# A change to a kernel

A Trainium2 kernel in raw Bass. Each change is traced through the code before it is run; then its result is given, and at the end why.

## The inputs

From the reference program:

~~~python
D_MODEL = 2048
BATCH = 1
SEQ = 256
DEPTH = 2
DEC_BATCH = 1
DEC_SEQ = 64
PAST_LEN = 512
CHUNK = 64
QBLOCK = 128
HEAD_DIM = 64
MIX_WIDTH = D_MODEL
GROUP_WIDTH = MIX_WIDTH // 4
A_HEADS = GROUP_WIDTH // HEAD_DIM
A_KV_HEADS = 2
A_WINDOW = 128
A_WIN_CHUNKS = A_WINDOW // CHUNK
B_HEADS = 4
B_QK_DIM = 64
B_V_DIM = GROUP_WIDTH // B_HEADS
C_HEADS = 8
C_Q_RANK = 384
C_KV_RANK = 128
C_NOPE = 64
C_ROPE = 32
C_V_DIM = GROUP_WIDTH // C_HEADS
ROPE_THETA = 10000.0
D_HEADS = 8
D_HEAD_DIM = GROUP_WIDTH // D_HEADS
D_FF = 4 * D_MODEL
PLE_DIM = 256
NORM_EPS = 1e-6
NEG = -1e30
IN_SPLITS = (A_HEADS * HEAD_DIM, A_KV_HEADS * HEAD_DIM, A_KV_HEADS * HEAD_DIM,
             B_HEADS * 2 * B_QK_DIM, B_HEADS * 2 * B_QK_DIM, B_HEADS * B_V_DIM,
             C_Q_RANK, C_KV_RANK, C_ROPE,
             D_HEADS * D_HEAD_DIM, D_HEADS * D_HEAD_DIM, D_HEADS * D_HEAD_DIM, D_HEADS)
IN_WIDTH = sum(IN_SPLITS)
kernel_name = 'hybrid_stream_encoder_step'
~~~

The reference program's inputs, by name, type and shape:

~~~text
x_prompt: float32 [1, 256, 2048]
x_sample: float32 [1, 64, 2048]
p_prompt: float32 [2, 1, 256, 256]
p_sample: float32 [2, 1, 64, 256]
cache_a_k: float32 [2, 1, 128, 2, 64]
cache_a_v: float32 [2, 1, 128, 2, 64]
cache_b_k: float32 [2, 1, 512, 4, 2, 64]
cache_b_v: float32 [2, 1, 512, 4, 128]
cache_c_kv: float32 [2, 1, 512, 128]
cache_c_krope: float32 [2, 1, 512, 32]
cache_d_k: float32 [2, 1, 512, 8, 64]
cache_d_v: float32 [2, 1, 512, 8, 64]
cache_d_logf: float32 [2, 1, 512, 8]
g_mix: float32 [2, 2048]
w_in: float32 [2, 2048, 4392]
a_gq: float32 [2, 64]
a_gk: float32 [2, 64]
a_sinks: float32 [2, 8]
b_gq: float32 [2, 64]
b_gk: float32 [2, 64]
b_lq1: float32 [2, 64]
b_lk1: float32 [2, 64]
b_lq2: float32 [2, 64]
b_lk2: float32 [2, 64]
b_gout: float32 [2, 128]
c_gcq: float32 [2, 384]
c_wq_up: float32 [2, 384, 768]
c_gckv: float32 [2, 128]
c_wkv_up: float32 [2, 128, 1024]
c_gqn: float32 [2, 64]
c_gkn: float32 [2, 64]
c_gqr: float32 [2, 32]
c_gkr: float32 [2, 32]
d_gq: float32 [2, 64]
d_gk: float32 [2, 64]
d_bf: float32 [2, 8]
w_out: float32 [2, 2048, 2048]
g_mlp: float32 [2, 2048]
w_up: float32 [2, 2048, 8192]
w_down: float32 [2, 8192, 2048]
g_ple: float32 [2, 2048]
w_ple: float32 [2, 256, 2048]
w_ple_gate: float32 [2, 2048, 2048]
~~~

## The kernel

This version passes the check below. Parts that the changes do not touch are left out, as marked.

~~~python
import concourse.bass as bass
from concourse import mybir
from contextlib import ExitStack
DM, SEQ, DSEQ, PAST, DEPTH = 2048, 256, 64, 512, 2
TOK = SEQ + DSEQ
CHUNK, WINDOW = 64, 128
HD = 64
ROPE, CQR, CKVR = 32, 384, 128
FF, PLE = 8192, 256
EPS = 1e-6
NEG = -1e30
KB = DM // 128
# ... lines 13 to 19 stand in the diff
T_ID, T_TRI, T_NDA, T_NDB, T_MC, T_MD, T_NDS, T_COS, T_SIN, T_END = (
    0, 128, 256, 512, 768, 896, 1024, 1600, 1648, 1696)
VECS = [("a_gq", HD), ("a_gk", HD), ("b_gq", HD), ("b_gk", HD), ("d_gq", HD), ("d_gk", HD), ("c_gcq", CQR),
        ("c_gckv", CKVR), ("c_gkr", ROPE), ("c_gqn", HD), ("c_gqr", ROPE), ("c_gkn", HD), ("b_gout", 128),
        ("a_sinks", 8), ("d_bf", 8), ("b_lq1", HD), ("b_lk1", HD), ("b_lq2", HD), ("b_lk2", HD), ("lam_init", 2)]
# ... lines 25 to 30 left out
MAPS = 4
def items_of(group):
    return [((0, 1), 0, 128), ((2, 3), 128, 128)] if group == "B" else [((m,), m * HD, HD) for m in range(MAPS)]
# ... lines 34 to 36 left out
def build(nc, I, O):
# ... lines 38 to 41 left out
    with ctx:
        f32r = mybir.dt.float32r
        top = [nc.sbuf_base + (-nc.sbuf_base) % 64]
        def sb(name, shape, dtype=f32, at=None):
            words = 1
            for n in shape[1:]:
                words *= n
            if at is None:
                at = top[0]
                top[0] += 4 * (words + (-words) % 8)
            return nc.alloc_sbuf_tensor_at(name, shape, dtype, offset=at)
        def sem(name):
            return ctx.enter_context(nc.semaphore(name))
        x = sb("x", [128, KB, TOK])
        at = top[0]
        xg = sb("xg", [128, KB * TOK + 64])
        xhi = sb("xhi", [128, KB, TOK], f32r, at)
        at = top[0]
        hid = sb("hid", [128, KB, TOK])
        hhi = sb("hhi", [128, KB, TOK], f32r, at)
        ring = sb("ring", [128, RING, 1024])
        table = sb("table", [128, T_END])
        vec = sb("vec", [128, VW])
        gains = sb("gains", [128, 3, KB])
# ... lines 66 to 72 stand in the diff
        flog = sb("flog", [128, 7, 8])
        fcum = sb("fcum", [128, 7, 8])
        fsm = sb("fsm", [128, 8, 24])
        mx = sb("mx", [128, N_MAPS, 3])
# ... lines 77 to 88 left out
        at = top[0]
        proj_ac = sb("proj_ac", [128, 3, 768], at=at)
# ... lines 91 to 95 left out
        cqT = sb("cqT", [128, 3 * TOK + 64])
# ... lines 97 to 109 left out
        at = top[0]
# ... lines 111 to 115 left out
        ps = ctx.enter_context(nc.psum_tensor("ps", [128, 8, 512], f32))
# ... lines 117 to 123 left out
        def v(name):
            w = dict(VECS)[name]
            return vec[:, VOFF[name]:VOFF[name] + w]
        raw_loaded = [sem(f"raw_loaded{i}") for i in range(RING)]
        unit_used = sem("unit_used")
# ... lines 129 to 143 left out
        proj_full = sem("proj_full")
        proj_copied = sem("proj_copied")
# ... lines 146 to 154 left out
        fz_ready = sem("fz_ready")
        fz_act = sem("fz_act")
        flog_ready = sem("flog_ready")
# ... lines 158 to 181 left out
        proj_free = sem("proj_free")
# ... lines 183 to 187 left out
        y_copied = sem("y_copied")
        pad_cleared = sem("pad_cleared")
        cleared = sem("cleared")
        pe_passed = sem("pe_passed")
# ... lines 192 to 200 stand in the diff
        SLOPE_A = [2.0 ** -(h + 1) for h in range(8)]
# ... lines 202 to 219 stand in the diff
        AT = {}
        STREAM = [(no, u) for no, u, t in pieces("A") if t == 0]
        for _g, _next in ("AB", "BC", "CD"):
            _todo = pieces(_next)
# ... lines 224 to 230 stand in the diff
            assert not _todo
            if _g == "B":
                STREAM += [("out0", i) for i in range(KB // 2)]
        STREAM += [("out1", i) for i in range(KB)]
        OUT_AT = {}
        for _round, _jobs in enumerate(((3,), (6, 7))):
            _n = 0
            for _j in _jobs:
                for _place, _w in OUT_FILL[_j].items():
                    OUT_AT[_j, _place] = [(_round, _n + i) for i in range(_w)]
                    _n += _w
            assert _n == KB
        assert len(STREAM) == TAIL0
        POS = {unit: i for i, unit in enumerate(STREAM)}
        def out_bank(b):
            return 5 + b % 3
        def chunk_bank(no):
            return 0 if no == 1 else 5
        NORM = {n: i for i, n in enumerate(["A", "B", "O2", "O3", "C", "L4", "L5", "D"])}
# ... lines 250 to 316 left out
        def _(sp):
            def load(l, q4, u, dst_cols, src, tail=False):
                s = u % RING
                if tail:
                    sp.wait_ge(lo_ready, l * TAIL + 4 * q4 + u + 1 - TAIL0 - RING)
                else:
                    sp.wait_ge(unit_used, l * UNITS + 4 * q4 + u + 1)
                dst = ring[:, s, 0:dst_cols]
                if len(src.shape) == 3:
                    dst = dst.rearrange("p (a n) -> p a n", a=src.shape[1])
                sp.dma_start(dst, src).then_inc(raw_loaded[s], 16)
            def chunk(l, q4, w, rows, cols, ncol, kb):
                for u in range(KB // kb):
                    src = w[l, bass.ds(rows + u * kb * 128, kb * 128), bass.ds(cols, ncol)]
                    load(l, q4, u, kb * ncol, src.rearrange("(a p) n -> p a n", p=128), True)
            for tile in range(2):
                sp.dma_start(hid[:, :, :].rearrange("p a b -> p (a b)")[:, tile * DM:(tile + 1) * DM],
                             I["x_prompt"][0, tile * 128:(tile + 1) * 128, :]).then_inc(x_loaded, 16)
            sp.dma_start(arena[0:DSEQ, 0:DM], I["x_sample"][0, :, :]).then_inc(x_loaded, 16)
# ... lines 336 to 346 stand in the diff
                        load(l, i // RING, i % RING, (k1 - k0) * n,
# ... lines 348 to 357 stand in the diff
                    for u in range(2):
                        n, k = 2 * c + u, OUT_K[1][1] + 2 * u
                        load(l, (TAIL0 + n) // RING, n % RING, 1024,
                             I["w_out"][l, k * 128:(k + 2) * 128, 512 * c:512 * (c + 1)].rearrange("(a p) n -> p a n", p=128),
# ... lines 362 to 375 stand in the diff
                             hid[:, :, :].rearrange("p a b -> p (a b)")[:, tile * DM:(tile + 1) * DM]).then_inc(x_loaded, 16)
            sp.wait_ge(y_copied, 12)
            sp.dma_start(O["y_sample"][0, :, :], arena[0:DSEQ, 0:DM]).then_inc(x_loaded, 16)
            sp.wait_ge(x_loaded, 96)
# ... lines 380 to 382 left out
        def _(pool):
            def hold(s, value):
                pool.wait_ge(s, value)
                pool.sem_inc(pool_passed, 1)
            pool.dma_start(table[:, :], I["table"]).then_inc(table_loaded, 16)
            pool.sem_inc(proj_free, 1)
            for t, val in ((ones[:, :], 1.0), (eps[:, :], EPS), (xg[:, KB * TOK:], 0.0),
                           (acc[:, TOK:], 0.0), (mx[:, :, :], 0.0), (flog[:, :, :], 0.0)):
                nc.gpsimd.memset(t, val)
            nc.gpsimd.memset(sums[:, :, :], 1.0).then_inc(cleared, 1)
            with pool.Fori(0, DEPTH) as l:
                hold(job_out, l * 8 + 1)
                with nc.allow_non_contiguous_dma("feature-major gains"):
                    pool.dma_start(gains[:, 0, :], I["g_mix"][l, :].rearrange("(a p) -> p a", p=128)).then_inc(mix_loaded, 16)
# ... lines 397 to 401 left out
                with nc.allow_non_contiguous_dma("feature-major gains"):
                    for i, name in enumerate(("g_mlp", "g_ple")):
                        pool.dma_start(gains[:, 1 + i, :], I[name][l, :].rearrange("(a p) -> p a", p=128)).then_inc(vec_loaded, 16)
                pool.dma_start(flog[:, 0:4, :], I["cache_d_logf"][l, 0, :, :].rearrange("(t p) h -> p t h", p=128))\
                    .then_inc(fc_loaded, 16)
                def loads(j):
# ... lines 408 to 410 left out
                    if g == "A":
                        pool.dma_start(kcache[:, 3, 0:HD], I["cache_a_k"][l, 0, :, hh, :]).then_inc(kc_loaded, 16)
# ... lines 413 to 416 left out
                    elif hh == 0:
                        pool.dma_start(kcache[:, :, 0:CKVR], I["cache_c_kv"][l, 0].rearrange("(t p) d -> p t d", p=128))\
                            .then_inc(kc_loaded, 16)
                        pool.dma_start(kcache[:, :, CKVR:CKVR + ROPE],
                                       I["cache_c_krope"][l, 0].rearrange("(t p) d -> p t d", p=128)).then_inc(kc_loaded, 16)
                    hold(job_out, l * 8 + j + 1)
                    if g == "A":
                        pool.dma_start(vtok[:, 3, 0:HD], I["cache_a_v"][l, 0, :, hh, :]).then_inc(vc_loaded, 16)
# ... lines 425 to 435 left out
                def stored_group(n):
                    pool.wait_ge(stored, 16 * (l * N_STORED + STORED[n]))
                    pool.sem_inc(proj_free, 1)
# ... lines 439 to 469 left out
                pool.dma_start(otmp[:, 0:2, :], I["p_prompt"][l, 0].rearrange("(t p) n -> p t n", p=128)).then_inc(ple_loaded, 16)
                pool.dma_start(otmp[0:DSEQ, 2, :], I["p_sample"][l, 0]).then_inc(ple_loaded, 16)
# ... lines 472 to 481 left out
        def _(pe):
            mm = nc.tensor.matmul
            def hold(s, value):
                pe.wait_ge(s, value)
                pe.sem_inc(pe_passed, 1)
            def unit(l, n):
                hold(raw_loaded[n % RING], 16 * (l * SLOT + n // RING + 1))
                return ring[:, n % RING, :]
            def tail_unit(l, q4, u):
                hold(lo_ready, l * TAIL + 4 * q4 + u + 1 - TAIL0)
                return [w[:, u % RING, :].rearrange("p (a n) -> p a n", a=UK) for w in (whi, wlo)]
# ... lines 493 to 497 left out
            def gemm_chunk(l, q4, half, chunk_no, src, before_unit=None, before_last=None, units=KB // UK, first=0):
                nk = UK
                hold(half_free, l * CHUNKS + chunk_no + 1)
                for u in range(units):
                    w = tail_unit(l, q4, first + u)
                    if before_unit:
                        before_unit(u)
                    for m in range(4):
                        if m == 3 and u == 0 and before_last:
                            before_last()
                        for k in range(nk):
                            last = product(ps[:, 4 * half + m, 0:TOK], w, k, m, src(u * nk + k),
                                           u == 0 and k == 0, u == units - 1 and k == nk - 1)
                        if u == units - 1 and m < 3:
                            last.then_inc(bank_full, 1)
                    last.then_inc(unit_used, 1)
            def x_block(k):
                return xhi[:, k, :], xlo[:, k, :]
            def hid_block(k):
# ... lines 517 to 524 left out
            def rms_feature(l, p, half):
                hold(acc_ready, l * 3 + p + 1)
                mm(ps[:, 4 * half + 3, 0:TOK], ones[:, :], acc[:, 0:TOK], start=True, stop=True).then_inc(rms_summed, 1)
            def w_in_piece(l, no, u, t):
                _, units, nk, ncol, _ = CHUNK_AT[no]
                if (u, t) == (0, 0) and no == WIN["D"][0][0]:
                    hold(wout_added, l * 2 * KB + KB)
                elif (u, t) == (0, 0) and no > 1:
                    hold(proj_copied, l * N_WIN + (1 if no == 2 else no))
                if t == 0:
                    unit(l, POS[no, u])
# ... lines 536 to 556 stand in the diff
                per_unit = (2, 1)[r]
                at = POS[f"out{r}", b // per_unit]
                if b % per_unit == 0:
                    unit(l, at)
                w = ring[:, at % RING, :].rearrange("p (a n) -> p a n", a=k1 - k0)
                c = b % per_unit * 128
                for k in range(k0, k1):
                    last = mm(ps[:, out_bank(b), 0:TOK], w[:, k - k0, c:c + 128], hid[:, k, :], start=(k == k0), stop=(k == k1 - 1))
                last.then_inc(unit_used if b % per_unit == per_unit - 1 else wout_full, 1)
            def fill(l, j, place):
                for no, u, t in AT.get((j, place), []):
                    w_in_piece(l, no, u, t)
                for r, b in OUT_AT.get((j, place), []):
                    w_out_block(l, r, b)
            def tr(out, in_):
                return nc.tensor.transpose(out, in_, ident[0:in_.shape[0], 0:in_.shape[0]])
            def prep(l, j):
                g = GROUPS[j] if j != "lat" else None
                for i, (what, m) in enumerate(PREP[j]):
# ... lines 576 to 579 left out
                    if what in ("q", "cq", "kn", "ckvn"):
                        src = {"q": lambda t: query_src(j, m, t), "kn": lambda t: new_key_src(j, m, t),
                               "cq": lambda t: proj_ac[:, t, m * 128:(m + 1) * 128],
                               "ckvn": lambda t: proj_ac[:, t, CQR:CQR + CKVR]}[what]
                        w = src(0).shape[1]
# ... lines 585 to 589 left out
                    else:
                        for t in range(3 if g == "A" else 0, 4):
                            src = kcache[:, t, 0:CKVR] if what == "ckvc" else cached_key_src(j, m, t)
                            last = tr(ps[0:src.shape[1], b, t * 128:(t + 1) * 128], src)
                        last.then_inc(prep_full, 1)
            def latents(l, j):
                hh = j - 4
                hold(pad_cleared, l + 1)
                a, d = prep_waits(l, "lat", len(PREP["lat"]))
                hold(prep_copied[0], a)
# ... lines 600 to 616 stand in the diff
                        hold(lat_copied[1], l * 12 + 6 * hh + i - 1)
                    if i == 5:
                        hold(lat_copied[0], l * 8 + 4 * hh + 1)
                    if i == 6:
                        hold(lat_copied[1], l * 12 + 6 * hh + 4)
                    last = mm(ps[:, lat_bank(i), :], ckvT[:, off:off + 128], wk, start=True, stop=True)
                    if i < 6:
                        last.then_inc(lat_full, 1)
                last.then_inc(unit_used, 1)
            def score_map(l, q):
# ... lines 627 to 630 left out
                if g == "B" and m == 2:
                    hold(probs_ready, l * N_MAPS + q - 1)
                kk = kT[0:K, km, :]
                n0 = min(ns, 512)
                qs = qT[0:K, m, 256:TOK]
                mm(S[0:DSEQ, 0:n0], qs, kk[:, k0:k0 + n0], start=True, stop=True)
# ... lines 637 to 711 left out
            for k in range(KB):
# ... lines 713 to 716 left out
                tr(ps[:, k % 8, 256:TOK], arena[0:DSEQ, k * 128:(k + 1) * 128]).then_inc(x_full, 1)
            pe.sem_inc(unit_used, RING)
            with pe.Fori(0, DEPTH) as l:
                hold(half_free, l * CHUNKS + 2)
                for no, u, t in pieces("A"):
                    w_in_piece(l, no, u, t)
                    if (no, u, t) == (0, 7, 2):
                        hold(acc_ready, l * 3 + 1)
                        for tile in range(3):
                            last = mm(ps[:, 3, tile:tile + 1], acc[:, tile * 128:(tile + 1) * 128], ones[:, 0:1],
                                      start=True, stop=True)
                        last.then_inc(rms_summed, 1)
                for j, g in enumerate(GROUPS):
                    if j:
                        hold(hid_copied, l * 16 + 2 * j)
                    if j == 4:
                        fill(l, j, "norm")
                        hold(group_ready, l * 4 + 3)
                        hold(kc_loaded, 16 * (l * KC[-1] + KC[4]))
                        prep(l, "lat")
                    if g == "C":
# ... lines 738 to 743 stand in the diff
                            for n, t in enumerate(tiles):
                                rows = DSEQ if t == 4 else 128
                                for e in tiles[:n]:
                                    mm(ps[:, 0, t * 8:(t + 1) * 8], ones[:, :], flog[:, e, :], start=(e == tiles[0]), stop=False)
                                last = mm(ps[:, 0, t * 8:(t + 1) * 8], tri[0:rows, :], flog[0:rows, t, :], start=(n == 0), stop=True)
                        last.then_inc(fcum_full, 1)
                    fill(l, j, "prep")
# ... lines 751 to 755 left out
                    prep(l, j)
                    attention(l, j)
                hold(hid_copied, (l + 1) * 16)
                hold(wout_added, (l + 1) * 2 * KB)
                for c in range(4):
                    gemm_chunk(l, TAIL0 // RING, c % 2, c, lambda k: hid_block(OUT_K[1][1] + k), units=2, first=2 * c,
                               before_unit=((lambda u: hold(split_ready, l * 36 + 4)) if c == 0 else
                                            (lambda u: transpose_embeddings(l) if u == 1 else None) if c == 2 else None))
                    if c == 2:
# ... lines 765 to 789 stand in the diff
                        hold(half_free, l * CHUNKS + 42)
                        rms_feature(l, 2, 1)
            hold(half_free, DEPTH * CHUNKS + 2)
            for i in range(12):
# ... lines 794 to 800 left out
        def norm_views(name):
# ... lines 802 to 804 left out
            if name == "C":
                return [(proj_ac[:, :, a:a + w].rearrange("p t (h d) -> p t h d", d=w), 3, 1, w, 3 * i)
                        for i, (a, w) in enumerate(((0, CQR), (CQR, CKVR), (512, ROPE)))]
            if name[0] == "L":
                return [(kext[:, :, :, 0:HD], 7, MAPS, HD, 0), (qext[:, :, :, 0:HD], 3, MAPS, HD, 28),
                        (qext[:, :, :, HD:CEXT], 3, MAPS, ROPE, 40)]
            return [(otok[:, :, :].rearrange("p t (h d) -> p t h d", d=128), 3, 2, 128, 0)]
        def sq_views(name):
            out, at = [], 0
# ... lines 814 to 817 left out
        def prep_target(j, what, m, b):
# ... lines 819 to 824 left out
            K = KEXTENT[GROUPS[j]]
# ... lines 826 to 834 left out
        def _(act):
            A = nc.scalar.activation
            def gain_pass(l):
                act.wait_ge(half_free, l * CHUNKS + 2)
                for b in range(KB):
                    A(xg[:, b * TOK:(b + 1) * TOK], x[:, b, :], ACT.Copy, scale=gains[:, 0, b:b + 1]).then_inc(gained, 1)
            def upper_halves(l, n):
                for s in range(RING):
                    act.wait_ge(raw_loaded[s], 16 * (l * SLOT + n + 1))
                    act.wait_ge(unit_used, l * UNITS + RING * n + s + 1)
                    A(whi[:, s, :], ring[:, s, :], ACT.Copy).then_inc(hi_ready, 1)
# ... lines 846 to 849 left out
            def rms_root(l, n, src, dst):
                act.wait_ge(rms_summed, l * N_RMS + n + 1)
                A(dst, src, ACT.Sqrt, bias=eps[:, 0:1], scale=1.0 / DM).then_inc(rms_ready, 1)
            def norm(l, name):
# ... lines 854 to 865 left out
            def prep(l, j):
# ... lines 867 to 886 left out
            def attention(l, j):
# ... lines 888 to 901 left out
                if GROUPS[j] == "B":
                    act.wait_ge(out_copied, l * N_ITEMS + its[-1] + 1)
                    norm(l, f"O{j}")
# ... lines 905 to 908 left out
            with act.Fori(0, DEPTH) as l:
# ... lines 910 to 912 left out
                act.wait_ge(proj_copied, l * N_WIN + 2)
                norm(l, "A")
                for j, g in enumerate(GROUPS):
                    if j == 2:
                        act.wait_ge(lam_in, l + 1)
                        A(lam[:, 2:4], lam[:, 0:2], ACT.Exp).then_inc(lam_exp, 1)
                        act.wait_ge(proj_copied, l * N_WIN + 5)
                        norm(l, "B")
# ... lines 921 to 930 stand in the diff
                        for i in range(0, 7, 2):
# ... lines 932 to 938 stand in the diff
                                .then_inc(lat_copied[0], 1)
                        act.wait_ge(lat_copied[1], l * 12 + 6 * hh + 6)
# ... lines 941 to 960 stand in the diff
                            rms_root(l, 1 + FG, ps[:, 7, 0:TOK], rroot[:, :])
                        sigmoids(l, c)
                sigmoids(l, 3)
        @block.vector
        def _(dve):
# ... lines 966 to 968 left out
            def done(ins):
                count[0] += 1
                ins.then_inc(step, 1)
                dve.wait_ge(step, here[0] + count[0])
            here = [None]
            def mul(out, a, b):
                return V.tensor_tensor(out, a, b, ALU.mult)
            def add(out, a, b):
                return V.tensor_tensor(out, a, b, ALU.add)
            def squares_pass(l, chunks):
                dve.wait_ge(half_free, l * CHUNKS + 2 + chunks)
                done(mul(hid[:, :, :], x[:, :, :], x[:, :, :]))
                V.tensor_reduce(acc[:, 0:TOK], hid[:, :, :].rearrange("p b t -> p t b"), X, ALU.add).then_inc(acc_ready, 1)
# ... lines 982 to 993 left out
            def copy_chunk(l, no):
                _, units, nk, ncol, c0 = CHUNK_AT[no]
                g = [g for g in "ABCD" if CHUNK_AT[no] in WIN[g]][0]
                if no == WIN[g][0][0]:
                    dve.wait_ge(proj_free, l * 4 + {"A": 1, "B": 1, "C": 2, "D": 3}[g])
                for t in range(3):
                    if t < 2:
                        dve.wait_ge(proj_full, l * 2 * N_WIN + 2 * no + t + 1)
                    else:
                        dve.wait_ge(unit_used, l * UNITS + POS[no, units - 1] + 1 + RING)
# ... lines 1004 to 1008 left out
                last.then_inc(proj_copied, 1)
            def filled(l, j, place):
                for no, u, t in AT.get((j, place), []):
                    if t == 2 and u == CHUNK_AT[no][1] - 1:
                        copy_chunk(l, no)
                for r, b in OUT_AT.get((j, place), []):
                    if r == 0 and b % 2 == 0:
                        dve.wait_ge(wout_full, l * KB // 2 + b // 2 + 1)
                    else:
                        dve.wait_ge(unit_used, l * UNITS + POS[f"out{r}", b // (2, 1)[r]] + 1 + RING)
                    add(x[:, b, :], ps[:, out_bank(b), 0:TOK], x[:, b, :]).then_inc(wout_added, 1)
            def norm(l, name):
# ... lines 1021 to 1043 left out
            def prep(l, j):
# ... lines 1045 to 1049 left out
            def bias_and_max(l, j, maps):
                g, hh = GROUPS[j], j % 2
                for m in maps:
# ... lines 1053 to 1071 left out
                    if g == "A":
                        sink = v("a_sinks")[:, q:q + 1].broadcast_to([128, 3])
                        done(V.tensor_tensor(mx[:, q, :], mx[:, q, :], sink, ALU.max))
                        V.tensor_tensor(es[:, q, :], sink, mx[:, q, :], ALU.subtract).then_inc(sink_ready, 1)
                    V.tensor_scalar(sm[:, q, :], mx[:, q, :], -scale_of(g), None, ALU.mult).then_inc(shift_ready, 1)
# ... lines 1077 to 1128 left out
            def block_done(l, n0, no, m, units=8):
                if m < 3:
                    dve.wait_ge(bank_full, l * 3 * CHUNKS + 3 * no + m + 1)
                else:
                    dve.wait_ge(unit_used, l * UNITS + n0 + units + RING)
# ... lines 1134 to 1150 left out
            with dve.Fori(0, DEPTH) as l:
# ... lines 1152 to 1160 left out
                done(mul(otmp[:, 0, HD:2 * HD], v("b_lq2"), v("b_lk2")))
                V.tensor_reduce(lam[:, 0:2], otmp[:, 0, 0:2 * HD].rearrange("p (a d) -> p a d", a=2), X, ALU.add)\
                    .then_inc(lam_in, 1)
                norm(l, "A")
                gain(heads("A", 0, 512), v("a_gq"), 3, 8, HD)
                gain(heads("A", 512, 640), v("a_gk"), 3, 2, HD).then_inc(group_ready, 1)
                for j, g in enumerate(GROUPS):
                    if j == 2:
                        dve.wait_ge(lam_exp, l + 1)
                        done(V.tensor_tensor(lam[:, 4:5], lam[:, 2:3], lam[:, 3:4], ALU.subtract))
                        done(add(lam[:, 5:6], lam[:, 4:5], vec[:, VOFF["lam_init"]:VOFF["lam_init"] + 1]))
                        norm(l, "B")
                        gain(heads("B", 0, 512), v("b_gq"), 3, 8, HD)
                        gain(heads("B", 512, 1024), v("b_gk"), 3, 8, HD).then_inc(group_ready, 1)
                    if j == 4:
                        norm(l, "C")
                        mul(proj_ac[:, :, 0:512], proj_ac[:, :, 0:512],
                            vec[:, VOFF["c_gcq"]:VOFF["c_gcq"] + 512].unsqueeze(1).broadcast_to([128, 3, 512]))
                        done(mul(proj_ac[:, :, 512:544], proj_ac[:, :, 512:544],
                                 v("c_gkr").unsqueeze(1).broadcast_to([128, 3, ROPE])))
# ... lines 1181 to 1205 stand in the diff
                        hh = j - 4
                        for t in range(3):
# ... lines 1208 to 1214 stand in the diff
                            dve.wait_ge(lat_full, l * 16 + 8 * hh + 2 + i + 1)
                            src = ps[:, lat_bank(i), :].rearrange("p (m d) -> p m d", m=MAPS)
                            V.tensor_copy(kext[:, i, :, 0:HD], src[:, :, 0:HD])
                            V.tensor_copy(vtok[:, i, :].rearrange("p (m d) -> p m d", m=MAPS), src[:, :, HD:128])\
                                .then_inc(lat_copied[1], 1)
                        norm(l, f"L{j}")
                        gain(kext[:, :, :, 0:HD], v("c_gkn"), 7, MAPS, HD)
                        done(gain(qext[:, :, :, :], vec[:, VOFF["c_gqn"]:VOFF["c_gqn"] + CEXT], 3, MAPS, CEXT))
                        a = otmp[:, 0, 0:192].rearrange("p (t m n) -> p t m n", t=3, m=MAPS)
                        b = otmp[:, 1, 0:192].rearrange("p (t m n) -> p t m n", t=3, m=MAPS)
                        c4 = cos.unsqueeze(2).broadcast_to([128, 3, MAPS, 16])
                        s4 = sin.unsqueeze(2).broadcast_to([128, 3, MAPS, 16])
                        rope(qext[:, :, :, HD:HD + 16], qext[:, :, :, HD + 16:CEXT], c4, s4, a, b)
                        dve.wait_ge(kc_loaded, 16 * (l * KC[-1] + KC[4]))
                        V.tensor_copy(kext[:, 0:4, :, HD:CEXT],
                                      kcache[:, 0:4, CKVR:CKVR + ROPE].unsqueeze(2).broadcast_to([128, 4, MAPS, ROPE]))
                        V.tensor_copy(kext[:, 4:5, :, HD:CEXT],
                                      proj_ac[:, 2:3, 512:544].unsqueeze(2).broadcast_to([128, 1, MAPS, ROPE]))
                        V.tensor_copy(kext[:, 5:7, :, HD:CEXT],
                                      proj_ac[:, 0:2, 512:544].unsqueeze(2).broadcast_to([128, 2, MAPS, ROPE]))\
# ... lines 1235 to 1243 stand in the diff
                    if g == "D":
                        hh = j % 2
                        K, Q = kext_of("D"), qext_of("D")
                        dve.wait_ge(kc_loaded, 16 * (l * KC[-1] + KC[j]))
# ... lines 1248 to 1251 left out
                        nk = proj_bd[:, :, 512 + hh * 256:768 + hh * 256].rearrange("p t (m d) -> p t m d", m=MAPS)
                        nq = proj_bd[:, :, hh * 256:(hh + 1) * 256].rearrange("p t (m d) -> p t m d", m=MAPS)
                        V.tensor_copy(K[:, 4:5, :, 0:HD], nk[:, 2:3, :, :])
                        V.tensor_copy(K[:, 5:7, :, 0:HD], nk[:, 0:2, :, :])
                        V.tensor_copy(Q[:, :, :, 0:HD], nq)
                        V.tensor_scalar(K[:, :, :, HD], fcum[:, :, sel], -(HD ** 0.5), None, ALU.mult)
                        V.memset(K[:, :, :, HD + 1], 1.0)
                        V.memset(Q[:, :, :, HD], 1.0)
                        V.tensor_scalar(Q[:, 0:2, :, HD + 1], fcum[:, 5:7, sel], HD ** 0.5, None, ALU.mult)
                        V.tensor_scalar(Q[:, 2:3, :, HD + 1], fcum[:, 4:5, sel], HD ** 0.5, None, ALU.mult)\
                            .then_inc(ext_ready, 1)
                    prep(l, j)
# ... lines 1264 to 1281 left out
                with dve.Fori(0, FG) as g:
# ... lines 1283 to 1285 left out
                    V.reciprocal(rfeat[:, :], rroot[:, :]).then_inc(inv_ready, 1)
                    dve.wait_ge(inv_ready, l * (FG + 1) + g + 1)
                    for c in range(4):
                        for m in range(4):
                            block_done(l, MLP0 + 64 * g + 8 * c, 4 + 8 * g + c, m)
                            ins = V.scalar_tensor_tensor(out=t0[:, m % 2, :], in0=ps[:, 4 * (c % 2) + m, 0:TOK], scalar=0.0,
# ... lines 1292 to 1299 left out
                            V.tensor_tensor(hlo[:, 4 * c + m, :], t1[:, m % 2, :], hhi[:, 4 * c + m, :].bitcast(f32),
                                            ALU.subtract).then_inc(hid_ready, 1)
# ... lines 1302 to 1307 left out
                for c in range(4):
# ... lines 1309 to 1312 left out
                    if c == 0:
                        dve.wait_ge(half_free, l * CHUNKS + 2 + 4 + 8 * FG)
# ... lines 1315 to 1320 left out
                V.reciprocal(rfeat[:, :], rroot[:, :]).then_inc(inv_ready, 1)
                dve.wait_ge(inv_ready, (l + 1) * (FG + 1))
# ... lines 1323 to 1328 left out
                for b in range(KB):
# ... lines 1330 to 1333 left out
                    mul(t0[:, b % 2, :], ps[:, 4 * (c % 2) + m, 0:TOK], rfeat[:, :]).then_inc(sig_in, 1)
# ... lines 1335 to 1372 left out
    for tile, first in enumerate((0, 128, PAST)):
# ... lines 1374 to 1378 left out
def kernel(**inputs):
# ... lines 1380 to 1383 left out
    arrays, I, O = {}, {}, {}
    for name, a in {**inputs, **constants()}.items():
        a = np.ascontiguousarray(a)
        arrays[f"in_{name}"] = a
        I[name] = nc.dram_tensor(f"in_{name}", a.shape, mybir.dt.from_np(a.dtype), kind="ExternalInput").ap()
    for name, shape in OUTS:
        O[name] = nc.dram_tensor(f"out_{name}", shape, mybir.dt.float32, kind="ExternalOutput").ap()
# ... lines 1391 to 1393 left out
~~~

## The check

Each version is built for the chip and then run in the instruction-level simulator with its race detector on. The run must end, and the outputs must be finite and agree with the reference within bounds. A version can fail by a data race, a semaphore race, a deadlock, NaN or inf, wrong values, a read of memory that it has not written, or a refusal by the build. The simulator fills memory that was never written with NaN and refuses most reads of bytes that still belong to an earlier tile.

## Change 1, to the kernel above

~~~diff
--- before.py
+++ after.py
@@ -13,7 +13,7 @@
 UK = 2
 RING = 4
 FG = FF // DM
-W_A, W_B, W_CL, W_CR, W_D, W_F = 0, 768, 2304, 2816, 2848, 4384
+W_A, W_B, W_C, W_D = 0, 768, 2304, 2848
 CEXT, DEXT = HD + ROPE, HD + 2
 KEYS = PAST + DSEQ
 ALLK = KEYS + SEQ
@@ -66,7 +66,7 @@
         ones = sb("ones", [128, 128])
         eps = sb("eps", [128, 1])
         arena = sb("arena", [128, KB * TOK])
-        proj_bd = arena[:, 0:3 * 1536].rearrange("p (t n) -> p t n", t=3)
+        proj_bd = arena[:, 0:3 * 1544].rearrange("p (t n) -> p t n", t=3)
         plout = arena[:, :].rearrange("p (b n) -> p b n", b=KB)
         otok = sb("otok", [128, 3, 256])
         otmp = sb("otmp", [128, 3, 256])
@@ -192,9 +192,10 @@
         pool_passed = sem("pool_passed")
         step = sem("dve_step")
         block = ctx.enter_context(nc.Block())
-        UNITS, TAIL0 = 400, 100
+        UNITS, TAIL0 = 408, 108
         TAIL = UNITS - TAIL0
         MLP0 = TAIL0 + 8
+        Q_MLP, Q_PLE = MLP0 // RING, MLP0 // RING + 16 * FG
         SLOT = UNITS // RING
         CHUNKS = 44
         N_RMS = 2 + FG
@@ -202,18 +203,18 @@
         SLOPE_B = [2.0 ** -(2 * (h + 1)) for h in range(4)]
         WIN = {"A": [(0, 8, 2, 512, 0), (1, 4, 4, 256, 512)],
                "B": [(2, 8, 2, 512, 0), (3, 8, 2, 512, 512), (4, 8, 2, 512, 1024)],
-               "C": [(5, 8, 2, 512, 0), (6, 2, 16, 40, 512)],
-               "D": [(7, 8, 2, 512, 0), (8, 8, 2, 512, 512), (9, 8, 2, 512, 1024)]}
+               "C": [(5, 4, 4, 256, 0), (6, 8, 2, 288, 256)],
+               "D": [(7, 8, 2, 512, 0), (8, 8, 2, 512, 512), (9, 8, 2, 264, 1024), (10, 4, 4, 256, 1288)]}
         CHUNK_AT = {c[0]: c for cs in WIN.values() for c in cs}
         N_WIN = len(CHUNK_AT)
         FILL = {0: {"prep": 6, "copied": 1, "T0": 7, "V0": 1, "T1": 9, "T2": 8, "V2": 1, "T3": 6, "V3": 1},
                 1: {"prep": 3, "copied": 1, "T0": 4, "T1": 7, "V1": 1, "T2": 6, "V2": 1, "T3": 6, "V3": 1, "out": 2},
-                2: {"prep": 8, "copied": 1, "S0": 3, "T0": 5, "V0": 1, "T1": 6, "out": 6},
+                2: {"prep": 8, "copied": 1, "S0": 3, "T0": 8, "V0": 2, "T1": 9, "V1": 1, "out": 4},
                 4: {"norm": 6, "lat": 10, "copied": 1, "T0": 4, "V0": 1, "T1": 2, "T2": 5, "V2": 1, "T3": 5, "V3": 1},
-                5: {"lat": 10, "copied": 1, "T0": 1, "T1": 7, "V1": 1, "T2": 6, "V2": 1, "T3": 6, "V3": 1, "out": 2}}
+                5: {"lat": 10, "copied": 1, "T0": 1, "T1": 10, "V1": 2, "T2": 10, "V2": 2, "T3": 7, "V3": 1, "out": 4}}
         OUT_K = [(0, 4), (4, 12)]
         OUT_FILL = {3: {"prep": 3, "copied": 1, "S0": 2, "T0": 2, "V0": 1, "T1": 3, "V1": 1, "out": 3},
-                    6: {"prep": 3, "T0": 1, "V0": 1, "T1": 1, "T2": 1, "V2": 1, "T3": 1},
+                    6: {"norm": 3, "prep": 1, "T0": 1, "V0": 1, "T1": 1, "T2": 1, "T3": 1},
                     7: {"prep": 1, "T0": 1, "V0": 1, "T1": 1, "T2": 1, "V2": 1, "T3": 1}}
         def pieces(g):
             return [(no, u, t) for no, units, _, _, _ in WIN[g] for u in range(units) for t in range(3)]
@@ -224,7 +225,7 @@
             for _j in [j for j, g in enumerate(GROUPS) if g == _g and j in FILL]:
                 for _place, _n in FILL[_j].items():
                     if _place == "lat":
-                        STREAM += [("lat", 3 * (_j - 4) + i) for i in range(3)]
+                        STREAM += [("lat", 4 * (_j - 4) + i) for i in range(4)]
                     AT[_j, _place], _todo = _todo[:_n], _todo[_n:]
                     STREAM += [(no, u) for no, u, t in AT[_j, _place] if t == 0]
                     assert all(x[0] == y[0] for x, y in zip(AT[_j, _place], AT[_j, _place][1:]))
@@ -336,11 +337,10 @@
             with sp.Fori(0, DEPTH) as l:
                 for i, (no, u) in enumerate(STREAM):
                     if no == "lat":
-                        hh, part = u // 3, u % 3
-                        c0 = hh * 384 + part * 192
-                        src = (I["c_wq_up"][l, :, c0:c0 + 192].rearrange("(a p) n -> p a n", p=128) if part < 2
+                        hh, part = u // 4, u % 4
+                        src = (I["c_wq_up"][l, part * 128:(part + 1) * 128, hh * 384:(hh + 1) * 384] if part < 3
                                else I["c_wkv_up"][l, :, hh * 512:(hh + 1) * 512])
-                        load(l, i // RING, i % RING, (576, 576, 512)[part], src)
+                        load(l, i // RING, i % RING, src.shape[1], src)
                         continue
                     if no in ("out0", "out1"):
                         (k0, k1), n = OUT_K[int(no[3])], (256, 128)[int(no[3])]
@@ -348,10 +348,8 @@
                              I["w_out"][l, k0 * 128:k1 * 128, u * n:(u + 1) * n].rearrange("(a p) n -> p a n", p=128))
                         continue
                     _, _, nk, ncol, c0 = CHUNK_AT[no]
-                    first = {"A": W_A, "B": W_B, "C": W_CL, "D": W_D}[[g for g in WIN if CHUNK_AT[no] in WIN[g]][0]]
+                    first = {"A": W_A, "B": W_B, "C": W_C, "D": W_D}[[g for g in WIN if CHUNK_AT[no] in WIN[g]][0]]
                     cols, rows = (first + c0, ncol), (u * nk * 128, nk * 128)
-                    if ncol == 40:
-                        cols, rows = ((W_CR, ROPE), (W_F, 8))[u], (0, DM)
                     src = I["w_in"][l, rows[0]:rows[0] + rows[1], cols[0]:cols[0] + cols[1]]
                     load(l, i // RING, i % RING, nk * cols[1], src.rearrange("(a p) n -> p a n", p=128))
                 for c in range(4):
@@ -362,14 +360,14 @@
                              n >= RING)
                 with sp.Fori(0, FG) as g:
                     with sp.Fori(0, 4) as c:
-                        chunk(l, 27 + 16 * g + 2 * c, I["w_up"], 0, DM * g + 512 * c, 512, 2)
+                        chunk(l, Q_MLP + 16 * g + 2 * c, I["w_up"], 0, DM * g + 512 * c, 512, 2)
                     with sp.Fori(0, 4) as c:
-                        chunk(l, 35 + 16 * g + 2 * c, I["w_down"], DM * g, 512 * c, 512, 2)
+                        chunk(l, Q_MLP + 8 + 16 * g + 2 * c, I["w_down"], DM * g, 512 * c, 512, 2)
                 for c in range(4):
-                    load(l, 91, c, 1024, I["w_ple"][l, :, 512 * c:512 * (c + 1)].rearrange("(a p) n -> p a n", p=128),
+                    load(l, Q_PLE, c, 1024, I["w_ple"][l, :, 512 * c:512 * (c + 1)].rearrange("(a p) n -> p a n", p=128),
                          True)
                 with sp.Fori(0, 4) as c:
-                    chunk(l, 92 + 2 * c, I["w_ple_gate"], 0, 512 * c, 512, 2)
+                    chunk(l, Q_PLE + 1 + 2 * c, I["w_ple_gate"], 0, 512 * c, 512, 2)
             for tile in range(2):
                 sp.wait_ge(y_copied, 4 * (tile + 1))
                 sp.dma_start(O["y_prompt"][0, tile * 128:(tile + 1) * 128, :],
@@ -536,21 +534,18 @@
                     if no == 0:
                         hold(gained, l * KB + min(KB, (u + 1) * nk + 1))
                 w, out = ring[:, POS[no, u] % RING, :], ps[:, chunk_bank(no) + t, :]
-                if ncol == 40:
-                    n = (ROPE, 8)[u]
-                    wv, out, blocks, o = w[:, 0:KB * n].rearrange("p (a n) -> p a n", a=KB), out[:, ROPE * u:ROPE * u + n], KB, 0
-                else:
-                    wv, out, blocks, o = w[:, 0:nk * ncol].rearrange("p (a n) -> p a n", a=nk), out[:, 0:ncol], KB, u * nk
+                wv = w[:, 0:nk * ncol].rearrange("p (a n) -> p a n", a=nk)
                 for k in range(nk):
-                    at = (o + k) * TOK + t * 128
-                    last = mm(out, xg[:, at:at + 128], wv[:, k, :], start=(o + k == 0), stop=(o + k == blocks - 1))
+                    kk = u * nk + k
+                    last = mm(out[:, 0:ncol], xg[:, kk * TOK + t * 128:kk * TOK + t * 128 + 128], wv[:, k, :],
+                              start=(kk == 0), stop=(kk == KB - 1))
                 if t == 2:
                     last.then_inc(unit_used, 1)
                 elif u == units - 1:
                     last.then_inc(proj_full, 1)
             def w_out_block(l, r, b):
                 if b < 3:
-                    hold(proj_copied, l * N_WIN + (7, 10)[r])
+                    hold(proj_copied, l * N_WIN + (7, 11)[r])
                 else:
                     hold(wout_added, l * 2 * KB + r * KB + b - 2)
                 k0, k1 = OUT_K[r]
@@ -600,17 +595,16 @@
                 hold(prep_copied[1], d)
                 if hh:
                     hold(hid_copied, l * 16 + 2 * j)
-                w = [unit(l, POS["lat", 3 * hh + i])[:, 0:576].rearrange("p (a n) -> p a n", a=3) for i in range(2)]
+                w = [unit(l, POS["lat", 4 * hh + k])[:, 0:MAPS * CEXT] for k in range(3)]
                 for t in range(3):
-                    for i in range(2):
-                        for k in range(3):
-                            last = mm(ps[:, t, i * 192:(i + 1) * 192], cqT[:, k * TOK + t * 128:k * TOK + t * 128 + 128],
-                                      w[i][:, k, :], start=(k == 0), stop=(k == 2))
+                    for k in range(3):
+                        last = mm(ps[:, t, 0:MAPS * CEXT], cqT[:, k * TOK + t * 128:k * TOK + t * 128 + 128],
+                                  w[k], start=(k == 0), stop=(k == 2))
                     if t < 2:
                         last.then_inc(lat_full, 1)
                     else:
-                        last.then_inc(unit_used, 2)
-                wk = unit(l, POS["lat", 3 * hh + 2])[:, 0:512]
+                        last.then_inc(unit_used, 3)
+                wk = unit(l, POS["lat", 4 * hh + 3])[:, 0:512]
                 for i in range(7):
                     off = i * 128 if i < 5 else KEYS + (i - 5) * 128
                     if i in (2, 3, 4):
@@ -738,6 +732,7 @@
                         latents(l, j)
                         fill(l, j, "lat")
                     if j == 6:
+                        fill(l, j, "norm")
                         hold(flog_ready, l + 1)
                         hold(fc_loaded, 16 * (l + 1))
                         for tiles in ([0, 1, 2, 3, 4], [5, 6]):
@@ -765,25 +760,25 @@
                         hold(pleT_copied, l + 1)
                 with pe.Fori(0, FG) as g:
                     for c in range(4):
-                        gemm_chunk(l, 27 + 16 * g + 2 * c, c % 2, 4 + 8 * g + c, x_block,
+                        gemm_chunk(l, Q_MLP + 16 * g + 2 * c, c % 2, 4 + 8 * g + c, x_block,
                                    before_unit=(lambda u: hold(split_ready, l * 36 + 4 + 2 * u + 2)) if c == 0 else None,
                                    before_last=(lambda: hold(rms_ready, l * N_RMS + g + 2)) if c == 1 else None)
                         if c == 0:
                             hold(half_free, l * CHUNKS + 8 * g + 6)
                             rms_feature(l, 1, 1)
                     for c in range(4):
-                        gemm_chunk(l, 35 + 16 * g + 2 * c, c % 2, 8 + 8 * g + c, hid_block,
+                        gemm_chunk(l, Q_MLP + 8 + 16 * g + 2 * c, c % 2, 8 + 8 * g + c, hid_block,
                                    before_unit=(lambda u: hold(hid_ready, l * 64 + g * 16 + 2 * u + 2)) if c == 0 else None)
                 for c in range(4):
                     hold(half_free, l * CHUNKS + 36 + c + 1)
-                    w = tail_unit(l, 91, c)
+                    w = tail_unit(l, Q_PLE, c)
                     for m in range(4):
                         for k in range(2):
                             last = product(ps[:, 4 * (c % 2) + m, 0:TOK], w, k, m, (pleh[:, k, :], plel[:, k, :]),
                                            k == 0, k == 1)
                         last.then_inc(bank_full if m < 3 else unit_used, 1)
                 for c in range(4):
-                    gemm_chunk(l, 92 + 2 * c, c % 2, 40 + c, x_block,
+                    gemm_chunk(l, Q_PLE + 1 + 2 * c, c % 2, 40 + c, x_block,
                                before_unit=(lambda u: hold(split_ready, l * 36 + 20 + 2 * u + 2)) if c == 0 else None,
                                before_last=(lambda: hold(rms_ready, l * N_RMS + N_RMS)) if c == 1 else None)
                     if c == 0:
@@ -921,10 +916,6 @@
                     if j == 4:
                         act.wait_ge(proj_copied, l * N_WIN + 7)
                         norm(l, "C")
-                        act.wait_ge(fz_ready, 2 * l + 1)
-                        A(fsm[:, 2, :], fsm[:, 1, :], ACT.Exp, scale=-1.0).then_inc(fz_act, 1)
-                        act.wait_ge(fz_ready, 2 * l + 2)
-                        A(fsm[:, 5, :], fsm[:, 3, :], ACT.Ln).then_inc(fz_act, 1)
                         prep(l, "lat")
                     if g == "C":
                         hh = j - 4
@@ -932,7 +923,7 @@
                             if i < 6:
                                 act.wait_ge(lat_full, l * 16 + 8 * hh + 2 + i + 1)
                             else:
-                                act.wait_ge(unit_used, l * UNITS + POS["lat", 3 * hh + 2] + 1 + RING)
+                                act.wait_ge(unit_used, l * UNITS + POS["lat", 4 * hh + 3] + 1 + RING)
                             src = ps[:, lat_bank(i), :].rearrange("p (m d) -> p m d", m=MAPS)
                             A(kext[:, i, :, 0:HD], src[:, :, 0:HD], ACT.Copy)
                             A(vtok[:, i, :].rearrange("p (m d) -> p m d", m=MAPS), src[:, :, HD:128], ACT.Copy)\
@@ -941,20 +932,24 @@
                         act.wait_ge(lat_copied[0], l * 8 + 4 * hh + 4)
                         norm(l, f"L{j}")
                     if j == 6:
-                        act.wait_ge(proj_copied, l * N_WIN + 10)
+                        act.wait_ge(proj_copied, l * N_WIN + 11)
+                        act.wait_ge(fz_ready, 2 * l + 1)
+                        A(fsm[:, 2, :], fsm[:, 1, :], ACT.Exp, scale=-1.0).then_inc(fz_act, 1)
                         norm(l, "D")
+                        act.wait_ge(fz_ready, 2 * l + 2)
+                        A(fsm[:, 5, :], fsm[:, 3, :], ACT.Ln).then_inc(fz_act, 1)
                     prep(l, j)
                     attention(l, j)
                 for i in range(2):
                     upper_halves(l, TAIL0 // RING + i)
                 with act.Fori(0, FG) as g:
                     with act.Fori(0, 3) as i:
-                        upper_halves(l, 27 + 16 * g + i)
+                        upper_halves(l, Q_MLP + 16 * g + i)
                     rms_root(l, 1 + g, ps[:, 7, 0:TOK], rroot[:, :])
                     with act.Fori(3, 16) as i:
-                        upper_halves(l, 27 + 16 * g + i)
+                        upper_halves(l, Q_MLP + 16 * g + i)
                 for i in range(9):
-                    upper_halves(l, 91 + i)
+                    upper_halves(l, Q_PLE + i)
                     if i and i % 2 == 1 and i > 2:
                         c = (i - 3) // 2
                         if c == 0:
@@ -1181,25 +1176,6 @@
                         a = otmp[:, 0, 0:48].rearrange("p (t n) -> p t n", t=3)
                         b = otmp[:, 0, 48:96].rearrange("p (t n) -> p t n", t=3)
                         rope(proj_ac[:, :, 512:528], proj_ac[:, :, 528:544], cos, sin, a, b).then_inc(group_ready, 1)
-                        z, az, e, u, d, ln, r = (fsm[:, i, :] for i in range(7))
-                        done(add(z.rearrange("p (t h) -> p t h", t=3), proj_ac[:, :, 544:552],
-                                 v("d_bf").unsqueeze(1).broadcast_to([128, 3, 8])))
-                        done(V.tensor_scalar(az, z, -1.0, None, ALU.mult))
-                        V.tensor_tensor(az, az, z, ALU.max).then_inc(fz_ready, 1)
-                        dve.wait_ge(fz_act, 2 * l + 1)
-                        done(V.tensor_scalar(u, e, 1.0, None, ALU.add))
-                        V.tensor_scalar(d, u, 1.0, 1e-30, ALU.subtract, ALU.add).then_inc(fz_ready, 1)
-                        dve.wait_ge(fz_act, 2 * l + 2)
-                        done(V.reciprocal(r, d))
-                        done(V.tensor_scalar(ln, ln, 1e-30, None, ALU.add))
-                        done(mul(r, r, ln))
-                        done(mul(r, r, e))
-                        dve.wait_ge(proj_free, l * 4 + 1)
-                        zt, rt = z.rearrange("p (t h) -> p t h", t=3), r.rearrange("p (t h) -> p t h", t=3)
-                        for o, i, n in ((5, 0, 2), (4, 2, 1)):
-                            last = V.scalar_tensor_tensor(out=flog[:, o:o + n, :], in0=zt[:, i:i + n, :], scalar=0.0,
-                                                          in1=rt[:, i:i + n, :], op0=ALU.min, op1=ALU.subtract)
-                        last.then_inc(flog_ready, 1)
                         prep(l, "lat")
                         filled(l, j, "norm")
                     if g == "C":
@@ -1208,7 +1184,7 @@
                             if t < 2:
                                 dve.wait_ge(lat_full, l * 16 + 8 * hh + t + 1)
                             else:
-                                dve.wait_ge(unit_used, l * UNITS + POS["lat", 3 * hh + 1] + 1 + RING)
+                                dve.wait_ge(unit_used, l * UNITS + POS["lat", 4 * hh + 2] + 1 + RING)
                             V.tensor_copy(qext[:, t, :, :], ps[:, t, 0:MAPS * CEXT].rearrange("p (m d) -> p m d", m=MAPS))\
                                 .then_inc(lat_copied[1], 1)
                         for i in (1, 3, 5):
@@ -1235,9 +1211,30 @@
                             .then_inc(ext_ready, 1)
                         filled(l, j, "lat")
                     if j == 6:
+                        z, az, e, u, d, ln, r = (fsm[:, i, :] for i in range(7))
+                        dve.wait_ge(proj_copied, l * N_WIN + 11)
+                        done(add(z.rearrange("p (t h) -> p t h", t=3), proj_bd[:, :, 1536:1544],
+                                 v("d_bf").unsqueeze(1).broadcast_to([128, 3, 8])))
+                        done(V.tensor_scalar(az, z, -1.0, None, ALU.mult))
+                        V.tensor_tensor(az, az, z, ALU.max).then_inc(fz_ready, 1)
                         norm(l, "D")
+                        dve.wait_ge(fz_act, 2 * l + 1)
+                        done(V.tensor_scalar(u, e, 1.0, None, ALU.add))
+                        V.tensor_scalar(d, u, 1.0, 1e-30, ALU.subtract, ALU.add).then_inc(fz_ready, 1)
                         gain(heads("D", 0, 512), v("d_gq"), 3, 8, HD)
+                        dve.wait_ge(fz_act, 2 * l + 2)
+                        done(V.reciprocal(r, d))
+                        done(V.tensor_scalar(ln, ln, 1e-30, None, ALU.add))
+                        done(mul(r, r, ln))
+                        done(mul(r, r, e))
+                        dve.wait_ge(proj_free, l * 4 + 1)
+                        zt, rt = z.rearrange("p (t h) -> p t h", t=3), r.rearrange("p (t h) -> p t h", t=3)
+                        for o, i, n in ((5, 0, 2), (4, 2, 1)):
+                            last = V.scalar_tensor_tensor(out=flog[:, o:o + n, :], in0=zt[:, i:i + n, :], scalar=0.0,
+                                                          in1=rt[:, i:i + n, :], op0=ALU.min, op1=ALU.subtract)
+                        last.then_inc(flog_ready, 1)
                         gain(heads("D", 512, 1024), v("d_gk"), 3, 8, HD).then_inc(group_ready, 1)
+                        filled(l, j, "norm")
                         dve.wait_ge(group_ready, 4 * l + 4)
                         dve.wait_ge(fcum_full, l + 1)
                         done(V.tensor_copy(fcum[:, :, :], ps[:, 0, 0:56].rearrange("p (t h) -> p t h", t=7)))
~~~

### Trace

1. Hunks in order.
 - Constants: `W_C` replaces `W_CL`/`W_CR`; `W_F` goes.
 - `proj_bd` rows widen from 1536 to 1544 words in `arena`.
 - `UNITS, TAIL0 = 408, 108`; new `Q_MLP`, `Q_PLE`.
 - `WIN`: C is chunks 5, 6; D is 7 to 10. `FILL` 2 and 5 and `OUT_FILL` 6 change; four "lat" units per C job.
 - - SP: sources for "lat" and `w_in`; MLP and PLE take `Q_MLP` and `Q_PLE`.
 - PE: the 40-column case goes, `latents` is rewritten, and `fill(l, j, "norm")` is added at j == 6.
 - ACT: Exp and Ln of the forget gate move from j == 4 to j == 6.
 - DVE: the gate arithmetic moves likewise, and `filled(l, j, "norm")` is added.

2. Do columns still match weights? `IN_SPLITS` sums to 768 for A, 1536 for B (to 2304), 544 for C (to 2848) and 1544 for D (to 4392). C: chunk 5 is 256 at 0, chunk 6 is 288 at 256, ending at 544. D: 512, 512, 264, 256 end at 512, 1024, 1288, 1544. The gate is columns 1536:1544, which the new `add` reads. `units * nk` is 16 for every chunk (4*4, 8*2, 8*2, 8*2, 8*2, 4*4). Columns agree.

3. Space: `proj_bd` takes 3*1544 = 4632 words of `arena`'s 16*320 = 5120. Ring slots hold 1024 words: 4*256 = 1024, 2*288 = 576, 2*264 = 528, lat 384 and 512. Matmul widths 288, 264, 384 stay under 512 fp32, one PSUM bank. In bounds.

4. Does the stream meet `assert len(STREAM) == TAIL0`? A 12, B 24, C 12, D 28, lat 8, out0 8, out1 16: 108. `TAIL` stays 300 = 8 + 256 + 4 + 32. `MLP0` = 116, so `Q_MLP` = 29 and `Q_PLE` = 93; nine quads from 93 end at 101, and `SLOT` = 102. All divide by RING, so slots repeat across layers.

5. Piece sums. Job 2: 8+1+3 = 12 is chunk 5; 8+2+9+1+4 = 24 is chunk 6. Job 4: 6+10+1+4+1+2 = 24 is chunk 7; 5+1+5+1 = 12 plus job 5's 10+1+1 = 12 is chunk 8. Then 10+2+10+2 = 24 is chunk 9 and 7+1+4 = 12 is chunk 10. No place straddles two chunks, so the all-same-chunk assert holds. Round 1 of out: 3+1+1+1+1+1+1 = 9 plus 7 = 16.

6. Ring in `latents`: three units are held at once, then the fourth. At j = 4 "norm" has 6 pieces, two whole units; at j = 5 the preceding 12 pieces are four whole units. Nothing half used precedes lat. A load at position p waits `unit_used` p+1, with RING added at the start, so it needs p-3 units consumed; all four lat loads can be issued. PE adds 3, later 1. DVE's third copy waits `POS["lat", 4 * hh + 2] + 1 + RING`, reached exactly by the +3; ACT's last waits `4 * hh + 3`, reached by the +1.

7. Operands in `latents`: SP loads `c_wq_up` rows part*128 and columns hh*384, a two-dimensional source, so `load` skips its rearrange; `w[k]` is [128, 384], matched to `cqT` block k. One accumulation group now fills each of banks 0, 1, 2, with start at k 0 and stop at k 2. `lat_full` is still incremented for t 0 and 1. The product is the same.

8. Counters of 11. `proj_full` is waited at `l * 2 * N_WIN + 2 * no + t + 1`, two increments per chunk, 22 a layer. Chunk `no` holds `proj_copied` `no`; chunk 7 holds round 0's `wout_added`, whose first blocks held 7. Round 1 holds 11. ACT waits 7 for C and 11 for D. Banks 5 to 7 are therefore emptied before reuse.

9. Do new chunk boundaries block? Chunk 5 now ends in S0 and chunk 6 starts in T0, so PE needs DVE's copy at S0. `OUT_FILL[3]` already makes T0's block 7 wait for S0's block 4 (`b - 2` = 5 additions). Chunk 9 ends in V2, chunk 10 starts in T3. In job 3, block 11 in T1 waits for block 8 in V0, also a V-to-next-T dependency. The `attention` bodies are left out, but these places demonstrably support such an order. Job 2 "V1" is likewise a place used by `OUT_FILL[3]`.

10. Gate handshake. DVE writes z and az, raises `fz_ready` to 2l+1, then enters `norm`. ACT waits `proj_copied` 11, then `fz_ready` 2l+1, runs Exp, then its `norm`. DVE's post-norm wait of `fz_act` 2l+1 is met; it writes u with `done`, then d with `fz_ready` 2l+2. ACT's Ln reads row 3, which is u. DVE waits `fz_act` 2l+2 before `reciprocal(r, d)`, so d is complete. No circular wait in the printed lines. The moved arithmetic has seven `done` calls before and seven after, so the step total is kept.

11. Same-engine reads: the Trainium skill's Vector page says the DRAIN does not make a same-engine read-after-write safe. The new `add` reads `proj_bd` behind `dve.wait_ge(proj_copied, l * N_WIN + 11)`. z, u, ln and r are each followed by `done` before their readers. az's last write goes to ACT through `fz_ready`.

12. PE and DVE at j == 6: blocks 0, 1, 2 of round 1 go to banks 5, 6, 7 after `proj_copied` 11 and after `hid_copied` l*16+12, covering hid blocks 4 to 11. PE then holds `flog_ready`, which DVE raises before its `filled(l, j, "norm")`. DVE's additions wait for `POS["out1", b] + 1 + RING`, raised before PE's hold. `fcum_full` is waited only afterwards. Does PE stall on block 3 in "prep"? It needs 1 addition, which "norm" supplies.

13. Removed waits at j == 4: `fz_act`, `proj_free` l*4+1 and `flog_ready` move. PE's lat prep still holds `group_ready` l*4+3, raised by the rope. The `krope` copies come after later `done` waits. `flog` overwrites in layer 1 still wait `proj_free` l*4+1, which follows the earlier layer's four groups of stores. Rows 64 to 127 of tile 2 come from the same padded `xg` as before. What Pool waits for before its store of `flog` is left out.

14. The counts, columns, ring positions and handshakes agree; no printed line yields a fault. The riskiest new access is the gate's read of `proj_bd[:, :, 1536:1544]`, closed by `dve.wait_ge(proj_copied, l * N_WIN + 11)` and chunk 10 ending at 1544. The remaining doubt is what Pool's unprinted store of `flog` waits for. A pass is forecast.

Verdict before the run: it passes the check (chance of passing: 77 in 100).

### Result

The version passed the check.

## Why change 1 passed

A near version failed with a data race:

~~~text
RaceCondition: Single-core race (core 0)
READ(arena_60) without proper synchronization with prior op WRITE(arena_60) which is DVE instruction #473, but this READ is only synchronized with DVE instructions through #470.
Prior Instruction I-10942 : DVE TensorScalarPtr wait:S[proj_full]>=R[DVE_tmp_10939] out=[dt.float32@arena_60_set+1288:[[5120, 128], [1, 256]]] in=[dt.float32@ps_set+2560:[[4096, 128], [1, 256]], dt.float32@rtok_75_set:[[3, 128], [1, 1]]] op0=AluOpType.mult reverse0=False op1=AluOpType.bypass reverse1=False apply_transpose=False is_tensor_scalar_addr=False is_scalar_tensor_tensor=False is_tensor_tensor_scan=False negate_second_output=False 
[cut]
~~~

From that version to this one:

~~~diff
--- before.py
+++ after.py
@@ -1213,4 +1213,5 @@
                     if j == 6:
                         z, az, e, u, d, ln, r = (fsm[:, i, :] for i in range(7))
+                        dve.wait_ge(proj_copied, l * N_WIN + 11)
                         done(add(z.rearrange("p (t h) -> p t h", t=3), proj_bd[:, :, 1536:1544],
                                  v("d_bf").unsqueeze(1).broadcast_to([128, 3, 8])))
~~~

The gate's pre-activation moved into the last eight columns of `proj_bd`. The riskiest access is DVE's `add` of `proj_bd[:, :, 1536:1544]`, which reads what DVE's own chunk 10 copies wrote. `dve.wait_ge(proj_copied, l * N_WIN + 11)` keeps it right: each `copy_chunk` raises `proj_copied` once, on its last copy, so the eleventh count marks chunk 10 complete.

The near version lacks only that wait. Its message names a prior write at `arena_60_set+1288`, 256 wide, from `ps_set+2560`. That is chunk 10's tile 0: column offset 1288, bank 5 (2560 = 5 × 512). It covers columns 1288 to 1543, so it holds the gate's 1536 to 1543. The write is DVE instruction #473 and the read is ordered only through #470. The message does not print the reader; it is likely this `add`, since the added wait stands directly before it and cures the run.

The rule comes from the message and from the Trainium skill's Vector page: program order on one engine does not order a read after a write, and DRAIN does not either. The page measured stale tails only when the read directly follows the write; one intervening op removed them. Two further tile copies follow the named write, but tile 2's copy may directly precede the `add`. The chip's effect is not run.

The trace in hindsight. The forecast was right. Step 11 decided it: it names the same-engine hazard and the closing wait. Two side statements are false.

Step 8, "Chunk `no` holds `proj_copied` `no`": chunk 2 holds 1 (`1 if no == 2 else no`), and chunks 0 and 1 hold no `proj_copied`; the exception of chunk 7 the step names itself.

Step 13, "Removed waits at j == 4: `fz_act`, `proj_free` l*4+1 and `flog_ready`": on DVE `flog_ready` is an increment; the moved waits are `fz_act` twice and `proj_free`, and on ACT `fz_ready` twice.

Steps 9, 10 and 13 rested partly on left-out `attention`, `norm` and Pool lines. The pass settles, for the simulator, the doubt about Pool's unprinted store of `flog`.

To carry over. When a read moves to a buffer that the same Vector queue has just written, check that a wait or an explicit drain covers the last of those writes, here the wait on `proj_copied` at the count that includes the final chunk; queue order is not enough.
